# A change to a kernel

A Trainium2 kernel in Tile for eight cores. Each change is traced through the code before it is run; then its result is given, and at the end why.

## The inputs

From the reference program:

~~~python
D_MODEL = 1024
BATCH = 1
SEQ = 1024
DEPTH = 1
HEAD_DIM = 64
N_ATTN_HEADS = 8
N_KV_HEADS = 2
GQA_RATIO = N_ATTN_HEADS // N_KV_HEADS
ATTN_WIDTH = N_ATTN_HEADS * HEAD_DIM
KV_WIDTH = N_KV_HEADS * HEAD_DIM
CONV_GROUPS = 8
CONV_WIDTH = D_MODEL - ATTN_WIDTH
CONV_K = 3
CMP_BLOCK = 32
CMP_STRIDE = 16
CMP_HIDDEN = 256
SEL_BLOCK = 64
N_SELECT = 16
WINDOW = 512
Q_BLOCK = 64
SEL_FORCE = 1.0e6
REL_BUCKETS = 32
REL_MAX_DIST = 1024
D_FF = 4 * D_MODEL
N_MOD = 6
EPS = 1e-6
NEG = -1e30
IN_SIZES = [ATTN_WIDTH] + [KV_WIDTH] * 6 + [3 * N_ATTN_HEADS] + [CONV_WIDTH] * 3
IN_COLS = sum(IN_SIZES)
IN_OFFSETS = [int(v) for v in np.cumsum(IN_SIZES)[:-1]]
kernel_name = "hymba_nsa_shortconv_adaln_layer"
_first_inputs = setup_float32
_narrow_inputs = setup_float32
~~~

The reference program's inputs, by name, type and shape, before any split over the cores:

~~~text
x: bfloat16 [1, 1024, 1024]
c: bfloat16 [1, 1024]
w_in: bfloat16 [1, 1024, 2840]
q_norm: bfloat16 [1, 64]
k_norm: bfloat16 [1, 64]
cmp_pe_k: bfloat16 [1, 32, 64]
cmp_w1_k: bfloat16 [1, 2048, 256]
cmp_w2_k: bfloat16 [1, 256, 64]
cmp_pe_v: bfloat16 [1, 32, 64]
cmp_w1_v: bfloat16 [1, 2048, 256]
cmp_w2_v: bfloat16 [1, 256, 64]
rel_bias: bfloat16 [32, 8]
conv_w: bfloat16 [1, 3, 512]
w_out: bfloat16 [1, 1024, 1024]
norm1: bfloat16 [1, 1024]
norm2: bfloat16 [1, 1024]
w_ada: bfloat16 [1, 1024, 6144]
b_ada: bfloat16 [1, 6144]
w_ff1: bfloat16 [1, 1024, 4096]
w_ff2: bfloat16 [1, 4096, 1024]
~~~

## The kernel

This version passes the check below. Parts that the changes do not touch are left out, as marked.

~~~python
import numpy as np
import ml_dtypes
import concourse.bass as bass
import concourse.tile as tile
from concourse import mybir
BF = mybir.dt.bfloat16
F32 = mybir.dt.float32
AF = mybir.ActivationFunctionType
ALU = mybir.AluOpType
AX = mybir.AxisListType
CORES = ("core_a", "core_b", "hbm")
GROUPS = [list(range(8))]
# ... lines 13 to 15 left out
BIG = 1e30
# ... lines 17 to 32 left out
def kernel(tc, ins, outs):
    nc = tc.nc
    with tc.sbuf_pool(name="keep", bufs=1) as keep, tc.sbuf_pool(name="area", bufs=1) as area, \
            tc.psum_pool(name="pb", bufs=2) as pb, tc.psum_pool(name="pm", bufs=4) as pm, \
            tc.manual_schedule():
        body(tc, nc, ins, outs[0][0], keep, area, pb, pm)
def body(tc, nc, ins, out, keep, area, pb, pm):
    dve, act, pool, pe, sp = nc.vector, nc.scalar, nc.gpsimd, nc.tensor, nc.sync
    BLK = 16384
    REST = 9 * BLK
    def at(name, shape, dt, off, bufs=1):
        return area.tile(shape, dt, name=name, tag=name, offset=off, bufs=bufs)
    def ps():
        return pm.tile([128, 512], F32, name="mm", tag="mm")
    def psb():
        return pm.tile([128, 8, 128], BF, name="mmb", tag="mm")
    def big():
        return pb.tile([128, 1024], F32, name="big", tag="big")
    def dep(frm, to, why):
        tc.add_manual_dep(frm.ins, to.ins.name,
                          mybir.DependencyInfo(mybir.DependencyClass.Sync, mybir.DependencyReason.DATA), reason=why)
    def exchange(dst, src, **pattern):
        with tc.collective(replica_groups=GROUPS, shared_outs=[dst], sems=1) as cc:
            inc = cc.remote_dma_broadcast_einops(dst, src, remote_sem=cc.sems[0], **pattern)
            trig = cc.triggers[-1]
            cc.wait_inc(cc.sems[0], inc, acquire=[dst])
        return trig
    GATHER = "R p f -> S p R f"
    def keep_warm(n, w, src):
        p = ps()
        for _ in range(n):
            pe.matmul(p[:], lhsT=w, rhs=src, start=True, stop=True)
    act.preload_act_table_set("natural_log_exp_and_others")
    ident = keep.tile([128, 128], BF, name="ident")
    flip = keep.tile([128, 128], BF, name="flip")
    flipf = keep.tile([128, 128], F32, name="flipf")
    ones = keep.tile([128, 128], BF, name="ones")
    blk = keep.tile([128, 128], BF, name="blk")
    eps = keep.tile([128, 1], F32, name="eps")
    rb = keep.tile([33, 1], BF, name="rb")
    rows2 = keep.tile([37, 128], BF, name="rows2")
    valid = keep.tile([128, 1], F32, name="valid")
    pool.memset(ident[:], 1.0)
    pool.affine_select(out=ident[:], in_=ident[:], compare_op=ALU.is_equal, fill=0.0, base=0,
                       pattern=[[-1, 128]], channel_multiplier=1)
    pool.memset(flip[:], 1.0)
    pool.affine_select(out=flip[:], in_=flip[:], compare_op=ALU.is_equal, fill=0.0, base=-127,
                       pattern=[[1, 128]], channel_multiplier=1)
    pool.memset(valid[:], 1.0)
    pool.affine_select(out=valid[:], in_=valid[:], compare_op=ALU.is_ge, fill=0.0, base=96,
                       pattern=[[0, 1]], channel_multiplier=-1)
    dve.memset(eps[:], EPS)
    dve.memset(rb[:], 1.0)
    dve.memset(rows2[:], 0.0)
    dve.memset(ones[:], 1.0)
# ... lines 88 to 90 left out
    qs = at("qs", [128, 1024], BF, REST)
    qw = at("qw", [128, 1024], BF, REST + 2048)
    kT = at("kT", [128, 8, 128], BF, REST + 4096)
    vs = at("vs", [128, 8, 128], BF, REST + 6144)
    vw = at("vw", [128, 8, 128], BF, REST + 8192)
    M = at("M", [128, 1920], BF, REST + 10240)
    Mw = at("Mw", [128, 640], BF, REST + 14080)
    mixT = at("mixT", [128, 8, 128], BF, REST + 15360)
    kcT = at("kcT", [128, 64], BF, REST + 17408)
    vc = at("vc", [64, 64], BF, REST + 17536)
    zT = at("zT", [128, 1026], BF, 3 * BLK + 8320)
    dve.memset(qs[64:128, :], 0.0)
    dve.memset(qw[0:64, :], 0.0)
    dve.memset(zT[64:128, 0:2], 0.0)
    dve.memset(kcT[:], 0.0)
    pool.memset(vs[:, :, 64:128], 0.0)
    pool.memset(vw[:, :, 64:128], 0.0)
    cT = keep.tile([128, 1], BF, name="cT")
    sp.dma_start(out=cT[:], in_=ins["c"][:, :].rearrange("o p -> p o"))
    xo = at("xo", [128, 1024], BF, 14336)
    sp.dma_start(out=xo[:], in_=ins["x"][0])
    wada = ins["w_ada"][0]
    wadaA = at("wadaA", [128, 2048], BF, 0)
# ... lines 114 to 131 stand in the diff
    silu = keep.tile([128, 4], F32, name="silu")
    siluc = keep.tile([128, 1], BF, name="siluc")
    dve.tensor_scalar_max(silu[:, 3:4], cT[:], -80.0)
    act.activation(silu[:, 0:1], silu[:, 3:4], AF.Exp, scale=-1.0)
    dve.tensor_scalar_add(silu[:, 1:2], silu[:, 0:1], 1.0)
    dve.reciprocal(silu[:, 2:3], silu[:, 1:2])
    dve.tensor_mul(siluc[:], silu[:, 2:3], cT[:])
    xh = at("xh", [128, 1024], BF, 7 * BLK)
    xhT = at("xhT", [128, 8, 128], BF, 7 * BLK + 2048)
    junk = at("junk", [128, 512], BF, 7 * BLK + 4096)
    junk2 = at("junk2", [128, 512], BF, 7 * BLK + 5120)
    stat = keep.tile([128, 4], F32, name="stat")
    dve.tensor_tensor_reduce(out=junk[:], in0=xo[:, 0:512], in1=xo[:, 0:512], scale=1.0, scalar=0.0, op0=ALU.mult,
                             op1=ALU.add, accum_out=stat[:, 0:1])
    act.activation(junk2[:], xo[:, 512:1024], AF.Square, accum_out=stat[:, 1:2])
    dve.tensor_add(stat[:, 2:3], stat[:, 0:1], stat[:, 1:2])
    act.activation(stat[:, 3:4], stat[:, 2:3], AF.Ln, scale=1.0 / 1024, bias=eps[:])
    act.activation(stat[:, 3:4], stat[:, 3:4], AF.Exp, scale=-0.5)
    dve.tensor_scalar_mul(xh[:], xo[:], stat[:, 3:4])
    def mod_matvec(w, n):
        p = ps()
        for j in range(n):
            pe.matmul(p[:, j:j + 1], lhsT=w[:, j * 128:(j + 1) * 128], rhs=siluc[:], start=True, stop=True)
        part = keep.tile([128, n], F32, name=f"part{n}")
        allp = keep.tile([128, 8, n], F32, name=f"allp{n}")
        dve.tensor_copy(part[:], p[:, 0:n])
        return part, allp
# ... lines 159 to 192 stand in the diff
    wr = wkv[:, :, 0:256].rearrange("p k (a c) -> p k a c", a=2)
    def regroup(kh):
        for g in range(2):
            for j, w in enumerate((wk, wr)):
                dve.tensor_copy(wg[:, kh, j, g, :].rearrange("p k (a c) -> p k a c", a=2),
                                w[:, kh, :, g * 64:(g + 1) * 64])
    regroup(slice(0, 4))
    L = 2048
    row = at("row", [1, L], BF, 8192)
    strip_dram = nc.dram_tensor("strip_dram", [L], BF)
    for h in range(2):
        p = big()
# ... lines 205 to 216 stand in the diff
            dve.tensor_scalar(out=hTo[:, k, :], in0=xhT[:, k, :], scalar1=a1[:, k:k + 1], scalar2=modA[:, k:k + 1],
                              op0=ALU.mult, op1=ALU.add)
        else:
# ... lines 220 to 227 stand in the diff
    ksq = at("ksq", [128, 256], BF, 7 * BLK + 12288)
    krs = at("krs", [128, 256], F32, 7 * BLK + 12800)
    for g in range(2):
        for k in range(8):
            pe.matmul(kn[:, g * 128:(g + 1) * 128], lhsT=wg[:, k, 0, g, :], rhs=hTo[:, k, :], start=k == 0, stop=k == 7)
    act.activation(ksq[:], kn[:, 0:256], AF.Square)
    for g in range(2):
        for k in range(8):
            pe.matmul(raw[:, g * 128:(g + 1) * 128], lhsT=wg[:, k, 1, g, :], rhs=hTo[:, k, :], start=k == 0, stop=k == 7)
    p = ps()
    pe.matmul(p[:, 0:256], lhsT=blk[:], rhs=ksq[:], start=True, stop=True)
    for a in range(2):
        for k in range(8):
            o = 384 + 256 * a
            pe.matmul(nat[:, a * 128:(a + 1) * 128], lhsT=hTo[:, k, :], rhs=wkv[:, k, o:o + 128],
# ... lines 243 to 257 stand in the diff
            d = sp.dma_start(out=w1[b * 64:(b + 1) * 64, l:l + 16, :],
                             in_=ins[nm_][0].rearrange("(l d) h -> d l h", d=64)[:, l:l + 16, :])
            dep(d, kv_trigger, "prefetch behind the k/v exchange")
    w2k = at("w2k", [128, 2, 64], BF, 6 * BLK + 8192)
    w2v = at("w2v", [128, 2, 64], BF, 6 * BLK + 8448)
    sp.dma_start(out=w2k[:], in_=ins["cmp_w2_k"][0].rearrange("(a p) d -> p a d", p=128))
    sp.dma_start(out=w2v[:], in_=ins["cmp_w2_v"][0].rearrange("(a p) d -> p a d", p=128))
    wadaB = at("wadaB", [128, 4096], BF, 6 * BLK)
    sp.dma_start(out=wadaB[:], in_=wada[:, 2048:6144])
    wout = at("wout", [128, 8, 1024], BF, 8 * BLK)
    for h in range(2):
# ... lines 269 to 359 stand in the diff
    kAn = kA[:].rearrange("p s (n r) -> p (s n) r", r=16)
# ... lines 361 to 387 stand in the diff
    hv = at("hv", [128, 4, 64], F32, 6 * BLK + 11264)
    kcs = keep.tile([128, 66], F32, name="kcs")
# ... lines 390 to 411 stand in the diff
            for a in range(2):
                pe.matmul(p[0:63, b * 64:(b + 1) * 64], lhsT=hT[:, b, a, 0:63], rhs=w2[:, a, :],
                          start=a == 0, stop=a == 1)
        held["kv"] = p
        act.activation(kcs[0:63, 0:64], p[0:63, 0:64], AF.Square, accum_out=kcs[0:63, 64:65])
        act.activation(kcs[0:63, 65:66], kcs[0:63, 64:65], AF.Ln, scale=1.0 / 64, bias=eps[0:63])
        act.activation(kcs[0:63, 65:66], kcs[0:63, 65:66], AF.Exp, scale=-0.5)
        dve.tensor_copy(vc[0:63, :], p[0:63, 64:128])
        dve.tensor_scalar_mul(kcn[0:63, :], p[0:63, 0:64], kcs[0:63, 65:66])
    def compress_turn():
        tv = psb()
        pe.transpose(tv[0:64, 0, 0:63], kcn[0:63, :], ident[0:63, 0:63])
        dve.tensor_scalar_mul(kcT[0:64, 0:63], tv[0:64, 0, 0:63], gcol[0:64, :])
    oc = at("oc", [64, 1024], BF, REST + 48000)
    T1 = at("T1", [128, 8, 64], F32, REST + 42880)
    Pc = at("Pc", [128, 8, 64], BF, REST + 44928)
    PT = at("PT", [64, 1024], BF, REST + 45952)
    cst = keep.tile([128, 3, 8], F32, name="cst")
    t1 = T1[:, :, 0:63]
    def compressed_scores():
        sc = ps()
        for qt in range(8):
            pe.matmul(sc[:, qt * 64:qt * 64 + 63], lhsT=qs[:, qt * 128:(qt + 1) * 128], rhs=kcT[:, 0:63],
                      start=True, stop=True)
        for qt in range(8):
            u0 = 927 - 128 * qt
# ... lines 438 to 451 stand in the diff
            pe.matmul(pt[0:63, i * 128:(i + 1) * 128], lhsT=Pc[:, 4 * h + i, 0:63], rhs=flip[:], start=True, stop=True)
        (dve.tensor_copy if h else act.copy)(PT[0:63, h * 512:(h + 1) * 512], pt[0:63, :])
    def compressed_values(h):
        o = ps()
        pe.matmul(o[lo, :], lhsT=vc[0:63, :], rhs=PT[0:63, h * 512:(h + 1) * 512], start=True, stop=True)
        (dve.tensor_copy if h else act.copy)(oc[:, h * 512:(h + 1) * 512], o[lo, :])
    def spans(qt):
        nk = (qt + 1) * 128
        nw = min(qt + 1, 5) * 128
        return nk, nw, nk - nw
# ... lines 462 to 486 stand in the diff
        dve.tensor_tensor_reduce(out=dst, in0=s, in1=m, scale=1.0, scalar=3.0e38, op0=ALU.add,
                                 op1=ALU.min, accum_out=nm[:, b:b + 1])
    def probs(qt):
        P = at("P", [128, 1664], BF, REST + 31104, bufs=2)
        den = keep.tile([128, 2], F32, name="den", tag="den", bufs=2)
        return P, den
    def exps(qt, sc, P, den, b):
        nk, nw, k0 = spans(qt)
        S, nm, br = sc
        sl = (slice(640, 640 + nk), slice(0, nw))[b]
        act.activation(P[:, sl], S[:, sl], AF.Exp, scale=-1.0, bias=nm[:, b:b + 1], accum_out=den[:, b:b + 1])
    def weights(qt, den):
        dg = at("dg", [128, 2, 128], BF, REST + 41856, bufs=2)
        wgt = keep.tile([128, 2], F32, name="wgt", tag="wgt", bufs=2)
        dve.reciprocal(wgt[:], den[:])
        dve.tensor_mul(wgt[:], wgt[:], gates[:, qt, 1:3])
        for b in range(2):
            pool.tensor_scalar_mul(dg[:, b, :], flip[:], wgt[:, b:b + 1])
        return dg
    def groups(qt, P, dg):
        nk, nw, k0 = spans(qt)
        blocks = [(P[:, 640 + kt * 128:768 + kt * 128], dg[:, 0, :], vs[:, kt, :]) for kt in range(qt + 1)]
        blocks += [(P[:, kt * 128:(kt + 1) * 128], dg[:, 1, :], vw[:, k0 // 128 + kt, :]) for kt in range(nw // 128)]
        return [blocks[i:i + 4] for i in range(0, len(blocks), 4)]
    def turn(grp):
        pt = ps()
        for i, (pp, w, v) in enumerate(grp):
            pe.matmul(pt[:, i * 128:(i + 1) * 128], lhsT=pp, rhs=w, start=True, stop=True)
        return pt
    def evac(grp, pt, engine):
        pts = at("pts", [128, 512], BF, REST + 37760, bufs=4)
        n = len(grp) * 128
        (act.copy if engine == 0 else dve.tensor_copy)(pts[:, 0:n], pt[:, 0:n])
        return pts
    def accumulate(o, grp, pts, first, last):
        for i, (pp, w, v) in enumerate(grp):
# ... lines 523 to 624 stand in the diff
            compressed_turn(0)
            compressed_turn(1)
            compressed_values(0)
            compressed_values(1)
        if qt == 7:
            mix_lo = mixT[lo, 0:ADDED, :].rearrange("p a b -> p (a b)")
            dve.tensor_add(mix_lo, mix_lo, oc[:, 0:ADDED * 128])
            dve.tensor_add(mixT[lo, qt, :], o[lo, 0:128], oc[:, qt * 128:(qt + 1) * 128])
    w_ff1 = ins["w_ff1"][0].rearrange("(k p) n -> p k n", p=128)
    w_ff2 = ins["w_ff2"][0].rearrange("(h p) n -> p h n", p=128)
    wff1, wff2, stream = [], [], []
    def paced(d):
        if len(stream) >= 2:
            dep(d, stream[-2], "keep the queue short for the exchanges")
        stream.append(d)
    for j in range(4):
        t = at(f"wff1_{j}", [128, 8, 1024], BF, (1 + j) * BLK)
        wff1.append(t)
        for i in range(2):
            paced(sp.dma_start(out=t[:, :, i * 512:(i + 1) * 512],
                               in_=w_ff1[:, :, j * 1024 + i * 512:j * 1024 + (i + 1) * 512]))
    for j, b in enumerate((0, 5, 6, 7)):
        t = at(f"wff2_{j}", [128, 32, 256], BF, b * BLK)
        wff2.append(t)
        for i in range(2):
            paced(sp.dma_start(out=t[:, i * 16:(i + 1) * 16, :],
                               in_=w_ff2[:, i * 16:(i + 1) * 16, j * 256:(j + 1) * 256]))
    mixin = keep.tile([128, 8, 128], BF, name="mixin")
    exchange(mixin[:], mixT[:], rearrange="R p S f -> S p R f")
    a2 = keep.tile([128, 8], F32, name="a2")
    mod_sum(allpB, 32, modB, 16)
    dve.scalar_tensor_tensor(out=a2[:], in0=modB[:, 16:24], scalar=1.0, in1=vec[:, 56:64], op0=ALU.add, op1=ALU.mult)
    dg2 = []
    for d in range(8):
        t = at("dg2", [128, 128], BF, REST + 45952, bufs=8)
        pool.tensor_scalar_mul(t[:], ident[:], modB[:, 24 + d:25 + d])
        dg2.append(t)
# ... lines 662 to 669 left out
    keep_warm(8, ident[:], wout[:, 0, 0:512])
    for h in range(2):
        mo = ps()
# ... lines 673 to 676 left out
        for d in range(4 * h, 4 * h + 4):
            dve.scalar_tensor_tensor(out=x1T[:, d, :], in0=mo[:, (d % 4) * 128:(d % 4 + 1) * 128],
                                     scalar=modB[:, d:d + 1], in1=xTo[:, d, :], op0=ALU.mult, op1=ALU.add)
            act.activation(sq[:, d, :], x1T[:, d, :], AF.Square)
    pool.tensor_copy(x1b[:], x1T[:])
    p = ps()
    for d in range(8):
        pe.matmul(p[:, 0:128], lhsT=ones[:], rhs=sq[:, d, :], start=d == 0, stop=d == 7)
    act.activation(r2[:], p[:, 0:128], AF.Ln, scale=1.0 / 1024, bias=eps[:])
    act.activation(r2[:], r2[:], AF.Exp, scale=-0.5)
    for d in range(8):
        dve.scalar_tensor_tensor(out=hn[:, d, :], in0=x1T[:, d, :], scalar=a2[:, d:d + 1], in1=r2[:],
                                 op0=ALU.mult, op1=ALU.mult)
        act.activation(h2[:, d, :], hn[:, d, :], AF.Identity, bias=modB[:, 8 + d:9 + d])
    for gi in range(8):
        p = ps()
# ... lines 693 to 701 left out
    gp = big()
    for d in range(8):
        pe.matmul(gp[:, d * 128:(d + 1) * 128], lhsT=ones[:], rhs=dg2[d][:], start=True, stop=True)
    act.copy(g2bc[:], gp[:])
    tv = psb()
# ... lines 707 to 711 left out
    with tc.collective(replica_groups=GROUPS, shared_outs=[y[:] for y in yr], sems=len(chunks)) as cc:
        incs = []
        for (c0, n), y, sem in zip(chunks, yr, cc.sems):
            cs = slice(c0, c0 + n)
# ... lines 716 to 723 left out
            incs.append(cc.remote_dma_broadcast_einops(y[:], ys[:, 0:n], remote_sem=sem, repeat=GATHER))
        for y, sem, inc in zip(yr, cc.sems, incs):
            cc.wait_inc(sem, inc, acquire=[y[:]])
    for (c0, n), y in zip(chunks, yr):
        sp.dma_start(out=out.rearrange("(r p) d -> p r d", p=128)[:, :, c0:c0 + n], in_=y[:])
~~~

## The check

Each version is built for the chip and then run in the instruction-level simulator with its race detector on. The run must end, and the outputs must be finite and agree with the reference within bounds. A version can fail by a data race, a semaphore race, a deadlock, NaN or inf, wrong values, a read of memory that it has not written, or a refusal by the build. The simulator fills memory that was never written with NaN and refuses most reads of bytes that still belong to an earlier tile. Tile gives a tile its slot at its first write; tiles of one tag take their slots in the order in which the code first writes them, while other ready work may be reordered; a deadlock over slots is found when the kernel is built.

## Change 1, to the kernel above

~~~diff
--- before.py
+++ after.py
@@ -114,18 +114,18 @@
     sp.dma_start(out=wadaA[:, 0:1024], in_=wada[:, 0:1024])
     sp.dma_start(out=wadaA[:, 1024:2048], in_=wada[:, 1024:2048])
     w_in_k = ins["w_in"][0].rearrange("(k p) c -> p k c", p=128)
+    rows = keep.tile([64, 128], BF, name="rows")
+    sp.dma_start(out=rows[0:48, :], in_=ins["b_ada"][:, :].rearrange("o (a b) -> (o a) b", b=128))
+    sp.dma_start(out=rows[48:56, :], in_=ins["norm1"][:, :].rearrange("o (a b) -> (o a) b", b=128))
+    sp.dma_start(out=rows[56:64, :], in_=ins["norm2"][:, :].rearrange("o (a b) -> (o a) b", b=128))
     wkv = at("wkv", [128, 8, 768], BF, BLK)
     sp.dma_start(out=wkv[:, 0:4, :], in_=w_in_k[:, 0:4, 512:1280])
-    rows = keep.tile([64, 128], BF, name="rows")
-    pool.dma_start(out=rows[0:48, :], in_=ins["b_ada"][:, :].rearrange("o (a b) -> (o a) b", b=128))
-    pool.dma_start(out=rows[48:56, :], in_=ins["norm1"][:, :].rearrange("o (a b) -> (o a) b", b=128))
-    pool.dma_start(out=rows[56:64, :], in_=ins["norm2"][:, :].rearrange("o (a b) -> (o a) b", b=128))
-    sp.dma_start(out=wkv[:, 4:8, :], in_=w_in_k[:, 4:8, 512:1280])
-    pid_sp = sp.partition_id()
-    pid_dve = dve.partition_id()
     sp.dma_start(out=rb[0:32, :], in_=ins["rel_bias"][:, :])
     oh = at("oh", [33, 2048], BF, 4096)
     sp.dma_start(out=oh[:], in_=nc.inline_tensor(bucket_table(), name="bucket_table")[:, :])
+    sp.dma_start(out=wkv[:, 4:8, :], in_=w_in_k[:, 4:8, 512:1280])
+    pid_sp = sp.partition_id()
+    sp.dma_start(out=rows2[34:37, 64:128], in_=ins["conv_w"][0][:, bass.ds(pid_sp * 64, 64)])
     vec = keep.tile([128, 64], F32, name="vec")
     modA = keep.tile([128, 16], F32, name="modA")
     modB = keep.tile([128, 32], F32, name="modB")
@@ -159,34 +159,28 @@
     def mod_sum(allp, n, dst, off):
         s = keep.tile([128, n], F32, name=f"psum{n}")
         dve.tensor_reduce(out=s[:], in_=allp[:].rearrange("p r j -> p j r"), axis=AX.X, op=ALU.add)
-        dve.tensor_add(dst[:], s[:], vec[:, off:off + n])
+        return dve.tensor_add(dst[:], s[:], vec[:, off:off + n])
     partA, allpA = mod_matvec(wadaA, 16)
     xall = at("xall", [128, 8, 8, 128], BF, 2 * BLK)
     xallf = xall[:].rearrange("p r k t -> p r (k t)")
-    tp = psb()
-    for k in range(8):
-        pe.transpose(tp[:, k, :], xh[:, k * 128:(k + 1) * 128], ident[:])
-    tv = psb()
-    pe.transpose(tv[:, 0, 0:64], rows[:], ident[0:64, 0:64])
-    act.copy(xhT[:, 0:5, :], tp[:, 0:5, :])
-    dve.tensor_copy(xhT[:, 5:8, :], tp[:, 5:8, :])
+    for h in range(2):
+        tp = psb()
+        for k in range(4 * h, 4 * h + 4):
+            pe.transpose(tp[:, k % 4, :], xh[:, k * 128:(k + 1) * 128], ident[:])
+        (dve.tensor_copy if h else act.copy)(xhT[:, 4 * h:4 * h + 4, :], tp[:, 0:4, :])
     with tc.collective(replica_groups=GROUPS, shared_outs=[allpA[:], xallf], sems=2) as cc:
         inc_a = cc.remote_dma_broadcast_einops(allpA[:], partA[:], remote_sem=cc.sems[0], repeat=GATHER)
         inc_x = cc.remote_dma_broadcast_einops(xallf, xhT[:].rearrange("p k t -> p (k t)"), remote_sem=cc.sems[1],
                                                repeat=GATHER)
         cc.wait_inc(cc.sems[0], inc_a, acquire=[allpA[:]])
         cc.wait_inc(cc.sems[1], inc_x, acquire=[xallf])
-    wq = at("wq", [128, 8, 260], BF, 3 * BLK)
-    for s_, off in enumerate((0, 1304, 1816, 2328)):
-        sp.dma_start(out=wq[:, :, s_ * 64:(s_ + 1) * 64], in_=w_in_k[:, :, bass.ds(pid_sp * 64 + off, 64)])
-    with nc.allow_non_contiguous_dma(reason="three gate columns"):
-        sp.dma_start(out=wq[:, :, 256:259], in_=w_in_k[:, :, bass.ds(pid_sp * 3 + 1280, 3)])
     for dst, src in ((rows2[0:32, 0:64], ins["cmp_pe_k"][0]), (rows2[0:32, 64:128], ins["cmp_pe_v"][0])):
         pool.dma_start(out=dst, in_=src)
     for h in range(2):
         pool.dma_start(out=rows2[32:33, h * 64:(h + 1) * 64], in_=ins["q_norm"][:, :])
         pool.dma_start(out=rows2[33:34, h * 64:(h + 1) * 64], in_=ins["k_norm"][:, :])
-    sp.dma_start(out=rows2[34:37, 64:128], in_=ins["conv_w"][0][:, bass.ds(pid_sp * 64, 64)])
+    tv = psb()
+    pe.transpose(tv[:, 0, 0:64], rows[:], ident[0:64, 0:64])
     dve.tensor_copy(vec[:], tv[:, 0, 0:64])
     wg = at("wg", [128, 8, 2, 2, 128], BF, 8 * BLK)
     wk = wkv[:, :, 256:768].rearrange("p k (a c) -> p k a c", a=2)
@@ -205,12 +199,18 @@
         for q in range(2):
             o = h * 1024 + q * 512
             pe.matmul(p[0:1, q * 512:(q + 1) * 512], lhsT=rb[:], rhs=oh[:, o:o + 512], start=True, stop=True)
-        act.copy(row[:, h * 1024:(h + 1) * 1024], p[0:1, :])
+        (dve.tensor_copy if h else act.copy)(row[:, h * 1024:(h + 1) * 1024], p[0:1, :])
     sp.dma_start(out=strip_dram.ap().rearrange("(p l) -> p l", l=L), in_=row[:])
     a1 = keep.tile([128, 8], F32, name="a1")
     hTo = at("hTo", [128, 8, 128], BF, 12288)
     b1 = keep.tile([128, 8], BF, name="b1")
-    mod_sum(allpA, 16, modA, 0)
+    summed = mod_sum(allpA, 16, modA, 0)
+    wq = at("wq", [128, 8, 260], BF, 3 * BLK)
+    def load_wq(s_, off):
+        return sp.dma_start(out=wq[:, :, 4 + s_ * 64:68 + s_ * 64], in_=w_in_k[:, :, bass.ds(pid_sp * 64 + off, 64)])
+    dep(load_wq(0, 0), summed, "behind the token exchange")
+    with nc.allow_non_contiguous_dma(reason="three gate columns"):
+        sp.dma_start(out=wq[:, :, 1:4], in_=w_in_k[:, :, bass.ds(pid_sp * 3 + 1280, 3)])
     dve.scalar_tensor_tensor(out=a1[:], in0=modA[:, 8:16], scalar=1.0, in1=vec[:, 48:56], op0=ALU.add, op1=ALU.mult)
     for k in range(8):
         if k % 3 != 2:
@@ -220,8 +220,10 @@
             act.activation(hTo[:, k, :], xhT[:, k, :], AF.Identity, scale=a1[:, k:k + 1], bias=modA[:, k:k + 1])
     regroup(slice(4, 8))
     keep_warm(6, ident[:], junk[:])
-    send = at("send", [128, 2, 384], BF, BLK + 12288)
-    recv = at("recv", [128, 8, 2, 384], BF, 4 * BLK)
+    send = at("send", [128, 8, 384], BF, 4 * BLK + 6144)
+    send4 = send[:].rearrange("p (g s) f -> p g s f", g=2)
+    recv = at("recv", [128, 8, 384], BF, 4 * BLK)
+    kv1 = at("kv1", [128, 2, 256], BF, BLK + 12288)
     kn = ps()
     raw = ps()
     nat = ps()
@@ -243,15 +245,21 @@
                       start=k == 0, stop=k == 7)
     act.activation(krs[:], p[:, 0:256], AF.Ln, scale=1.0 / 64, bias=eps[:])
     act.activation(krs[:], krs[:], AF.Exp, scale=-0.5)
-    dve.tensor_copy(send[:, :, 128:256], raw[:, 0:256].rearrange("p (g t) -> p g t", g=2))
-    dve.tensor_mul(send[:, :, 0:128], kn[:, 0:256].rearrange("p (g t) -> p g t", g=2),
+    act.copy(kv1[:, :, 128:256], raw[:, 0:256].rearrange("p (g t) -> p g t", g=2))
+    dve.tensor_copy(send4[:, :, :, 128:256], kv1[:, :, 128:256].unsqueeze(2).to_broadcast([128, 2, 4, 128]))
+    for g in range(2):
+        act.copy(send4[:, g, :, 256:384].rearrange("p s (a c) -> p s a c", a=2),
+                 nat[:, 0:256].rearrange("p (a g c) -> p g a c", a=2, g=2)[:, g].unsqueeze(1)
+                 .to_broadcast([128, 4, 2, 64]))
+    dve.tensor_mul(kv1[:, :, 0:128], kn[:, 0:256].rearrange("p (g t) -> p g t", g=2),
                    krs[:].rearrange("p (g t) -> p g t", g=2))
-    act.copy(send[:, :, 256:384].rearrange("p g (a c) -> p a g c", a=2),
-             nat[:, 0:256].rearrange("p (a g c) -> p a g c", a=2, g=2))
+    packed = dve.tensor_copy(send4[:, :, :, 0:128], kv1[:, :, 0:128].unsqueeze(2).to_broadcast([128, 2, 4, 128]))
     b1c = at("b1c", [128, 8, 128], BF, BLK + 13824)
-    kv_trigger = exchange(recv[:].rearrange("p r g f -> p r (g f)"), send[:].rearrange("p g f -> p (g f)"),
-                          repeat=GATHER)
-    sp.dma_start(out=M[:], in_=bass.AP(strip_dram.ap().tensor, 0, [[1, 128], [1, 1920]]))
+    kv_trigger = exchange(recv[:], send[:], rearrange="R p S f -> S p R f")
+    d = sp.dma_start(out=M[:], in_=bass.AP(strip_dram.ap().tensor, 0, [[1, 128], [1, 1920]]))
+    dep(d, packed, "behind the k/v exchange")
+    for s_, off in enumerate((1304, 1816, 2328)):
+        load_wq(s_ + 1, off)
     w1 = at("w1", [128, 32, 256], BF, 5 * BLK)
     for l in range(0, 32, 16):
         for b, nm_ in enumerate(("cmp_w1_k", "cmp_w1_v")):
@@ -269,91 +277,97 @@
         sp.dma_start(out=wout[h * 64:(h + 1) * 64],
                      in_=ins["w_out"][0][h * 512:(h + 1) * 512, :].rearrange("(c p) n -> p c n", p=64))
     wqs = at("wqs", [128, 8, 260], BF, 3 * BLK + 4160)
-    for k in range(8):
-        dve.tensor_scalar_mul(wqs[:, k, 0:259], wq[:, k, 0:259], a1[:, k:k + 1])
+    GATE, QC, BU = slice(1, 4), slice(4, 132), slice(132, 260)
+    dve.tensor_mul(wqs[:, :, 1:68], wq[:, :, 1:68], a1[:].unsqueeze(2).to_broadcast([128, 8, 67]))
     dve.tensor_copy(b1[:], modA[:, 0:8])
-    dve.tensor_copy(b1c[:], modA[:, 0:8].unsqueeze(2).to_broadcast([128, 8, 128]))
-    dve.tensor_copy(flipf[:], flip[:])
-    xTo = keep.tile([128, 8, 128], BF, name="xTo")
-    tx = psb()
-    for k in range(8):
-        pe.transpose(tx[:, k, :], xo[:, k * 128:(k + 1) * 128], ident[:])
-    act.copy(xTo[:], tx[:])
-    keep_warm(10, ident[:], junk[:])
-    p = ps()
-    for j in range(2):
-        for k in range(8):
-            pe.matmul(p[:, j:j + 1], lhsT=wq[:, k, j * 128:(j + 1) * 128], rhs=b1[:, k:k + 1],
-                      start=k == 0, stop=k == 7)
-    for k in range(8):
-        pe.matmul(p[:, 2:5], lhsT=b1c[:, k, :], rhs=wq[:, k, 256:259], start=k == 0, stop=k == 7)
-    bias = keep.tile([128, 5], F32, name="bias")
-    dve.tensor_copy(bias[:], p[:, 0:5])
+    pool.tensor_copy(b1c[:], modA[:, 0:8].unsqueeze(2).to_broadcast([128, 8, 128]))
+    pool.tensor_copy(flipf[:], flip[:])
+    lo, hi = slice(0, 64), slice(64, 128)
+    bias = keep.tile([128, 4], F32, name="bias")
+    biasB = keep.tile([128, 2], F32, name="biasB")
     vecs = keep.tile([128, 37], F32, name="vecs")
-    tv = psb()
-    pe.transpose(tv[:, 0, 0:37], rows2[:], ident[0:37, 0:37])
-    dve.tensor_copy(vecs[:], tv[:, 0, 0:37])
-    peT = keep.tile([128, 32], BF, name="peT")
-    dve.tensor_copy(peT[:], vecs[:, 0:32])
-    gcol = keep.tile([128, 1], F32, name="gcol")
-    dve.scalar_tensor_tensor(out=gcol[:], in0=vecs[:, 32:33], scalar=-0.125, in1=vecs[:, 33:34],
-                             op0=ALU.mult, op1=ALU.mult)
-    dgc = keep.tile([128, 3, 64], BF, name="dgc")
-    for j in range(3):
-        dve.tensor_scalar_mul(dgc[64:128, j, :], ident[64:128, 64:128], vecs[64:128, 34 + j:35 + j])
     uT = at("uT", [128, 1024], BF, 3 * BLK + 10400)
     rsq = at("rsq", [64, 1024], F32, 7 * BLK + 6144)
     sqq = at("sqq", [64, 1024], BF, 7 * BLK + 10240)
-    lo, hi = slice(0, 64), slice(64, 128)
+    bT = at("bT", [64, 1024], BF, 3 * BLK + 12448)
     def tiles(ap):
         return ap.rearrange("p (t j) -> p t j", j=128)
-    def part_of(a, b):
-        return recv[:, :, bass.ds(g, 1), a:b].squeeze(2)
-    proj = []
-    def project(h, c0):
-        if c0 == 0:
-            proj.append(big())
-        ab = proj[h]
-        for _ in range(1):
-            for k in range(8):
-                pe.matmul(ab[:, 4 * c0:4 * c0 + 512], lhsT=wqs[:, k, c0:c0 + 128], rhs=xall[:, 4 * h:4 * h + 4, k, :],
-                          start=k == 0, stop=k == 7)
-    def norm_a(h):
-        cs = slice(h * 512, (h + 1) * 512)
-        act.activation(sqq[:, cs], proj[h][lo, 0:512], AF.Square, bias=bias[lo, 0:1])
-        act.activation(uT[hi, cs], proj[h][hi, 512:1024], AF.Identity, bias=bias[hi, 1:2])
-    def norm_b(h):
-        cs = slice(h * 512, (h + 1) * 512)
+    def half(h):
+        return slice(h * 512, (h + 1) * 512)
+    def project(c0, c1, h, o=0):
         p = ps()
-        pe.matmul(p[lo, :], lhsT=ones[lo, 0:64], rhs=sqq[:, cs], start=True, stop=True)
-        act.activation(rsq[:, cs], p[lo, :], AF.Ln, scale=1.0 / 64, bias=eps[lo])
-        act.activation(rsq[:, cs], rsq[:, cs], AF.Exp, scale=-0.5)
-    def make_z(h):
-        zs = slice(2 + h * 512, 2 + (h + 1) * 512)
-        cs = slice(h * 512, (h + 1) * 512)
-        dve.scalar_tensor_tensor(out=zT[hi, zs], in0=proj[h][hi, 0:512], scalar=bias[hi, 0:1], in1=uT[hi, cs],
-                                 op0=ALU.add, op1=ALU.mult)
-    def make_q(h):
-        cs = slice(h * 512, (h + 1) * 512)
-        dve.scalar_tensor_tensor(out=tiles(qs[lo, cs]), in0=tiles(proj[h][lo, 0:512])[:, :, ::-1],
+        for k in range(8):
+            pe.matmul(p[o:o + c1 - c0, :], lhsT=wqs[:, k, c0:c1], rhs=xall[:, 4 * h:4 * h + 4, k, :],
+                      start=k == 0, stop=k == 7)
+        return p
+    def norm_q(h, p):
+        act.activation(sqq[:, half(h)], p[lo, :], AF.Square, bias=bias[lo, 0:1])
+        n = ps()
+        pe.matmul(n[lo, :], lhsT=ones[lo, 0:64], rhs=sqq[:, half(h)], start=True, stop=True)
+        act.activation(rsq[:, half(h)], n[lo, :], AF.Ln, scale=1.0 / 64, bias=eps[lo])
+        act.activation(rsq[:, half(h)], rsq[:, half(h)], AF.Exp, scale=-0.5)
+    def make_q(h, p):
+        cs = half(h)
+        dve.scalar_tensor_tensor(out=tiles(qs[lo, cs]), in0=tiles(p[lo, :])[:, :, ::-1],
                                  scalar=bias[lo, 0:1], in1=tiles(rsq[:, cs])[:, :, ::-1], op0=ALU.add, op1=ALU.mult)
         dve.tensor_copy(qw[hi, cs], qs[lo, cs])
+    def make_bu(h, p):
+        act.activation(uT[hi, half(h)], p[hi, :], AF.Identity, bias=biasB[hi, 1:2])
+        act.activation(bT[:, half(h)], p[lo, :], AF.Identity, bias=biasB[lo, 1:2])
+    def make_z(h, p):
+        dve.scalar_tensor_tensor(out=zT[hi, 2 + h * 512:514 + h * 512], in0=p[hi, :], scalar=biasB[hi, 0:1],
+                                 in1=uT[hi, half(h)], op0=ALU.add, op1=ALU.mult)
     def conv(h):
         p = ps()
         for j in range(3):
             pe.matmul(p[lo, :], lhsT=dgc[hi, j, :], rhs=zT[hi, h * 512 + j:h * 512 + j + 512],
                       start=j == 0, stop=j == 2)
-        return p
-    bT = at("bT", [64, 1024], BF, 3 * BLK + 12448)
-    def make_b(h):
-        act.activation(bT[:, h * 512:(h + 1) * 512], proj[h][lo, 512:1024], AF.Identity, bias=bias[lo, 1:2])
-    def conv_gate(h, p):
-        dve.tensor_mul(mixT[hi, 4 * h:4 * h + 4, :].rearrange("p a b -> p (a b)"), p[lo, :],
-                       bT[:, h * 512:(h + 1) * 512])
-    g = pid_dve // 4
-    dve.tensor_scalar_mul(kT[:], part_of(0, 128), gcol[:])
-    dve.tensor_copy(vs[:, :, 0:64], part_of(256, 320))
-    dve.tensor_copy(vw[:, :, 0:64], part_of(320, 384))
+        dve.tensor_mul(mixT[hi, 4 * h:4 * h + 4, :].rearrange("p a b -> p (a b)"), p[lo, :], bT[:, half(h)])
+    p = ps()
+    for k in range(8):
+        pe.matmul(p[lo, 0:1], lhsT=wq[:, k, 4:68], rhs=b1[:, k:k + 1], start=k == 0, stop=k == 7)
+    for k in range(8):
+        pe.matmul(p[:, 1:4], lhsT=b1c[:, k, :], rhs=wq[:, k, GATE], start=k == 0, stop=k == 7)
+    dve.tensor_copy(bias[lo, 0:1], p[lo, 0:1])
+    dve.tensor_copy(bias[:, 1:4], p[:, 1:4])
+    q0 = project(4, 68, 0)
+    norm_q(0, q0)
+    xTo = keep.tile([128, 8, 128], BF, name="xTo")
+    tx = psb()
+    for k in range(8):
+        pe.transpose(tx[:, k, :], xo[:, k * 128:(k + 1) * 128], ident[:])
+    pg = ps()
+    for t in range(8):
+        for k in range(8):
+            pe.matmul(pg[:, t * 3:t * 3 + 3], lhsT=xall[:, t, k, :], rhs=wqs[:, k, GATE], start=k == 0, stop=k == 7)
+    gates = keep.tile([128, 8, 3], F32, name="gates")
+    graw = keep.tile([128, 24], F32, name="graw")
+    make_q(0, q0)
+    act.copy(xTo[:], tx[:])
+    dve.tensor_add(gates[:], pg[:, 0:24].rearrange("p (t j) -> p t j", j=3),
+                   bias[:, 1:4].unsqueeze(1).to_broadcast([128, 8, 3]))
+    dve.tensor_scalar_max(gates[:], gates[:], -80.0)
+    act.activation(gates[:], gates[:], AF.Exp, scale=-1.0)
+    tv = psb()
+    pe.transpose(tv[:, 0, 0:37], rows2[:], ident[0:37, 0:37])
+    dve.tensor_copy(vecs[:], tv[:, 0, 0:37])
+    gcol = keep.tile([128, 1], F32, name="gcol")
+    dve.scalar_tensor_tensor(out=gcol[:], in0=vecs[:, 32:33], scalar=-0.125, in1=vecs[:, 33:34],
+                             op0=ALU.mult, op1=ALU.mult)
+    dve.tensor_scalar_add(gates[:], gates[:], 1.0)
+    dve.reciprocal(graw[:], gates[:].rearrange("p t j -> p (t j)"))
+    pf = ps()
+    pe.matmul(pf[:, 0:24], lhsT=flipf[:], rhs=graw[:], start=True, stop=True)
+    dve.tensor_copy(gates[:].rearrange("p t j -> p (t j)"), pf[:, 0:24])
+    dve.tensor_mul(gates[:, 0, 0:1], gates[:, 0, 0:1], valid[:])
+    peT = keep.tile([128, 32], BF, name="peT")
+    dve.tensor_copy(peT[:], vecs[:, 0:32])
+    dgc = keep.tile([128, 3, 64], BF, name="dgc")
+    for j in range(3):
+        pool.tensor_scalar_mul(dgc[64:128, j, :], ident[64:128, 64:128], vecs[64:128, 34 + j:35 + j])
+    dve.tensor_scalar_mul(kT[:], recv[:, :, 0:128], gcol[:])
+    pool.tensor_copy(vs[:, :, 0:64], recv[:, :, 256:320])
+    pool.tensor_copy(vw[:, :, 0:64], recv[:, :, 320:384])
     kTf = kT[:].rearrange("p s f -> p (s f)")
     kA = at("kA", [128, 8, 128], BF, 4 * BLK + 12288)
     kB = at("kB", [128, 8, 128], BF, 4 * BLK + 14336)
@@ -361,27 +375,19 @@
     kBn = kB[:].rearrange("p s (n r) -> p (s n) r", r=16)
     def compress_in(b):
         dst = (kA, kB)[b]
-        dve.tensor_add(dst[:].rearrange("p s (n r) -> p s n r", r=16),
-                       part_of(128, 256).rearrange("p s (n r) -> p s n r", r=16),
-                       peT[:, 16 * b:16 * b + 16].unsqueeze(1).unsqueeze(1).to_broadcast([128, 8, 8, 16]))
-    compress_in(0)
-    compress_in(1)
-    dve.tensor_copy(Mw[:], M[:, 384:1024])
-    pool.affine_select(out=Mw[:, 0:128], in_=Mw[:, 0:128], compare_op=ALU.is_ge, fill=BIG, base=-128,
-                       pattern=[[1, 128]], channel_multiplier=1)
-    gates = keep.tile([128, 8, 3], F32, name="gates")
-    graw = keep.tile([128, 24], F32, name="graw")
+        pool.tensor_add(dst[:].rearrange("p s (n r) -> p s n r", r=16),
+                        recv[:, :, 128:256].rearrange("p s (n r) -> p s n r", r=16),
+                        peT[:, 16 * b:16 * b + 16].unsqueeze(1).unsqueeze(1).to_broadcast([128, 8, 8, 16]))
     hps = []
-    def compress_mm(l0, l1):
+    def compress_mm(b, a):
         if not hps:
-            hps.extend([ps(), ps()])
-        for a in range(2):
-            for l in range(l0, l1):
-                src = kAn[:, 0:63, l] if l < 16 else kBn[:, 1:64, l - 16]
-                for b in range(2):
-                    r = slice(64 * b, 64 * b + 64)
-                    pe.matmul(hps[b][:, a * 64:a * 64 + 63], lhsT=w1[r, l, a * 128:(a + 1) * 128], rhs=src[r],
-                              start=l == 0, stop=l == 31)
+            hps.append(ps())
+        r = slice(64 * b, 64 * b + 64)
+        o = (2 * b + a) * 64
+        for l in range(32):
+            src = kAn[:, 0:63, l] if l < 16 else kBn[:, 1:64, l - 16]
+            pe.matmul(hps[0][:, o:o + 63], lhsT=w1[r, l, a * 128:(a + 1) * 128], rhs=src[r],
+                      start=l == 0, stop=l == 31)
     hT = at("hT", [128, 2, 2, 64], BF, 6 * BLK + 8704)
     hx = at("hx", [128, 4, 64], F32, 6 * BLK + 9216)
     hu = at("hu", [128, 4, 64], F32, 6 * BLK + 10240)
@@ -390,22 +396,21 @@
     kcn = keep.tile([128, 64], BF, name="kcn")
     held = {}
     def gelu_copy():
-        for b in range(2):
-            act.copy(hx[:, 2 * b:2 * b + 2, 0:63], hps[b][:, 0:128].rearrange("p (a n) -> p a n", a=2)[:, :, 0:63])
+        act.copy(hx[:, :, 0:63], hps[0][:, 0:256].rearrange("p (a n) -> p a n", a=4)[:, :, 0:63])
     def gelu_square():
         act.activation(hu[:, :, 0:63], hx[:, :, 0:63], AF.Square)
     def gelu_poly():
         x_, u_ = hx[:, :, 0:63], hu[:, :, 0:63]
-        dve.tensor_scalar(out=u_, in0=u_, scalar1=0.044715, scalar2=1.0, op0=ALU.mult, op1=ALU.add)
-        dve.tensor_mul(u_, u_, x_)
-        dve.tensor_scalar_max(u_, u_, -26.0)
+        pool.tensor_scalar(out=u_, in0=u_, scalar1=0.044715, scalar2=1.0, op0=ALU.mult, op1=ALU.add)
+        pool.tensor_mul(u_, u_, x_)
+        pool.tensor_scalar_max(u_, u_, -26.0)
     def gelu_sigmoid():
         u_, v_ = hu[:, :, 0:63], hv[:, :, 0:63]
         act.activation(v_, u_, AF.Exp, scale=-1.5957691216057308)
         act.activation(v_, v_, AF.Ln, bias=1.0)
         act.activation(v_, v_, AF.Exp, scale=-1.0)
     def gelu_out():
-        dve.tensor_mul(hT[:].rearrange("p b a n -> p (b a) n")[:, :, 0:63], hv[:, :, 0:63], hx[:, :, 0:63])
+        pool.tensor_mul(hT[:].rearrange("p b a n -> p (b a) n")[:, :, 0:63], hv[:, :, 0:63], hx[:, :, 0:63])
     def compress_out():
         p = ps()
         for b, w2 in enumerate((w2k, w2v)):
@@ -438,14 +443,14 @@
             dve.tensor_tensor_reduce(out=T1[:, qt, 0:63], in0=sc[:, qt * 64:qt * 64 + 63], in1=M[:, u0:u0 + 993:16],
                                      scale=1.0, scalar=3.0e38, op0=ALU.add, op1=ALU.min,
                                      accum_out=cst[:, 0, qt:qt + 1])
-        dve.tensor_sub(t1, t1, cst[:, 0, :].unsqueeze(2).to_broadcast([128, 8, 63]))
+        pool.tensor_sub(t1, t1, cst[:, 0, :].unsqueeze(2).to_broadcast([128, 8, 63]))
     def compressed_exp():
         act.activation(t1, t1, AF.Exp, scale=-1.0)
     def compressed_norm():
         dve.tensor_reduce(out=cst[:, 1, :], in_=t1, axis=AX.X, op=ALU.add)
         dve.reciprocal(cst[:, 2, :], cst[:, 1, :])
         dve.tensor_mul(cst[:, 2, :], cst[:, 2, :], gates[:, :, 0])
-        dve.tensor_mul(Pc[:, :, 0:63], t1, cst[:, 2, :].unsqueeze(2).to_broadcast([128, 8, 63]))
+        pool.tensor_mul(Pc[:, :, 0:63], t1, cst[:, 2, :].unsqueeze(2).to_broadcast([128, 8, 63]))
     def compressed_turn(h):
         pt = ps()
         for i in range(4):
@@ -462,25 +467,23 @@
     def products(qt):
         nk, nw, k0 = spans(qt)
         qcol = slice(qt * 128, (qt + 1) * 128)
-        if qt < 2:
-            sp_ = ps()
-            s1, s2 = sp_[:, 0:256], sp_[:, 256:512]
-        elif qt < 4:
-            sp_ = big()
-            s1, s2 = sp_[:, 0:512], sp_[:, 512:1024]
+        if qt < 4:
+            s1 = big()
+            s2 = s1[:, 512:1024]
         else:
             s1, s2 = big(), big()
-        for o in range(0, nk, 512):
-            e = min(nk, o + 512)
-            pe.matmul(s1[:, o:e], lhsT=qs[:, qcol], rhs=kTf[:, o:e], start=True, stop=True)
-        for o in range(0, nw, 512):
-            e = min(nw, o + 512)
-            pe.matmul(s2[:, o:e], lhsT=qw[:, qcol], rhs=kTf[:, k0 + o:k0 + e], start=True, stop=True)
         nm = keep.tile([128, 2], F32, name="nm", tag="nm", bufs=2)
         S = at("S", [128, 1664], F32, REST + 17792, bufs=2)
         m0 = (7 - qt) * 128
         return S, nm, ((S[:, 640:640 + nk], s1[:, 0:nk], M[:, m0:1024]),
                        (S[:, 0:nw], s2[:, 0:nw], Mw[:] if qt >= 4 else M[:, m0:1024]))
+    def product_mm(qt, sc, b):
+        nk, nw, k0 = spans(qt)
+        qcol = slice(qt * 128, (qt + 1) * 128)
+        dst, n, o0, q = ((sc[2][0][1], nk, 0, qs), (sc[2][1][1], nw, k0, qw))[b]
+        for o in range(0, n, 512):
+            e = min(n, o + 512)
+            pe.matmul(dst[:, o:e], lhsT=q[:, qcol], rhs=kTf[:, o0 + o:o0 + e], start=True, stop=True)
     def shift(sc, b):
         S, nm, br = sc
         dst, s, m = br[b]
@@ -523,102 +526,116 @@
             pe.matmul(o[:, 0:128], lhsT=v, rhs=pts[:, i * 128:(i + 1) * 128], start=first and i == 0,
                       stop=last and i == len(grp) - 1)
     ADDED = 7
-    project(0, 0)
-    project(0, 128)
-    norm_a(0)
-    make_z(0)
-    pg = ps()
-    for t in range(8):
+    sc = {}
+    def score(qt, b):
+        if b == 0:
+            sc[qt] = products(qt)
+        product_mm(qt, sc[qt], b)
+    Ps, dens, dgs = {}, {}, {}
+    def soft(qt, b):
+        if b == 0:
+            Ps[qt], dens[qt] = probs(qt)
+        exps(qt, sc[qt], Ps[qt], dens[qt], b)
+    for qt in range(2):
+        score(qt, 0)
+        score(qt, 1)
+    shift(sc[0], 0)
+    shift(sc[0], 1)
+    soft(0, 0)
+    soft(0, 1)
+    score(2, 0)
+    score(2, 1)
+    shift(sc[1], 0)
+    shift(sc[1], 1)
+    dgs[0] = weights(0, dens[0])
+    for k in range(8):
+        dve.tensor_scalar_mul(wqs[:, k, 68:260], wq[:, k, 68:260], a1[:, k:k + 1])
+    compress_in(0)
+    compress_in(1)
+    p = ps()
+    for j in range(2):
         for k in range(8):
-            pe.matmul(pg[:, t * 3:t * 3 + 3], lhsT=xall[:, t, k, :], rhs=wqs[:, k, 256:259], start=k == 0, stop=k == 7)
-    norm_b(0)
-    make_q(0)
-    make_b(0)
-    dve.tensor_add(gates[:], pg[:, 0:24].rearrange("p (t j) -> p t j", j=3),
-                   bias[:, 2:5].unsqueeze(1).to_broadcast([128, 8, 3]))
-    dve.tensor_scalar_max(gates[:], gates[:], -80.0)
-    act.activation(gates[:], gates[:], AF.Exp, scale=-1.0)
-    project(1, 0)
-    sc = products(0)
-    shift(sc, 0)
-    shift(sc, 1)
-    P, den = probs(0)
-    exps(0, sc, P, den, 0)
-    exps(0, sc, P, den, 1)
-    sc = products(1)
-    dve.tensor_scalar_add(gates[:], gates[:], 1.0)
-    dve.reciprocal(graw[:], gates[:].rearrange("p t j -> p (t j)"))
-    shift(sc, 0)
-    shift(sc, 1)
-    project(1, 128)
-    norm_a(1)
-    pf = ps()
-    pe.matmul(pf[:, 0:24], lhsT=flipf[:], rhs=graw[:], start=True, stop=True)
-    dve.tensor_copy(gates[:].rearrange("p t j -> p (t j)"), pf[:, 0:24])
-    dve.tensor_mul(gates[:, 0, 0:1], gates[:, 0, 0:1], valid[:])
-    dg = weights(0, den)
-    make_z(1)
+            pe.matmul(p[:, j:j + 1], lhsT=wq[:, k, 4 + j * 128:132 + j * 128], rhs=b1[:, k:k + 1],
+                      start=k == 0, stop=k == 7)
+    dve.tensor_copy(biasB[:], p[:, 0:2])
     for qt in range(8):
-        grps = groups(qt, P, dg)
+        grps = groups(qt, Ps[qt], dgs[qt])
         n = len(grps)
-        eng = [0, 1, 0, 0][:n]
-        nxt = None
+        pt, pts = [], []
+        pt.append(turn(grps[0]))
+        if qt < 6:
+            shift(sc[qt + 2], 0)
+        if qt < 7:
+            soft(qt + 1, 0)
+        if n > 1:
+            pt.append(turn(grps[1]))
+        pts.append(evac(grps[0], pt[0], 0))
+        if n > 1:
+            pts.append(evac(grps[1], pt[1], 1))
+        if qt == 0:
+            q1 = project(4, 132, 1)
+            score(3, 0)
+            score(3, 1)
+        elif qt < 5:
+            score(qt + 3, 0)
         if qt == 6:
             compressed_exp()
+            compressed_norm()
         if qt < 6:
-            nxt = products(qt + 2)
-            shift(nxt, 0)
-            shift(nxt, 1)
+            shift(sc[qt + 2], 1)
         if qt < 7:
-            P, den = probs(qt + 1)
-            exps(qt + 1, sc, P, den, 0)
-            exps(qt + 1, sc, P, den, 1)
-        sc = nxt
+            soft(qt + 1, 1)
+        if qt == 0:
+            norm_q(1, q1)
+            make_q(1, q1)
+            dve.tensor_copy(Mw[:], M[:, 384:1024])
         if qt == 2:
+            compress_mm(0, 0)
+            compress_mm(0, 1)
+        if qt == 3:
             gelu_square()
-        if qt == 3:
-            gelu_sigmoid()
         if qt == 4:
-            compress_out()
-        if qt == 6:
-            compressed_norm()
-        pts = []
-        pt = [turn(grps[0])]
-        pts.append(evac(grps[0], pt[0], eng[0]))
-        if n > 1:
-            pt.append(turn(grps[1]))
-            pts.append(evac(grps[1], pt[1], eng[1]))
+            compress_turn()
         o = ps()
         accumulate(o, grps[0], pts[0], True, n == 1)
+        if n > 2:
+            pt.append(turn(grps[2]))
+            pts.append(evac(grps[2], pt[2], 0))
+        if n > 1:
+            accumulate(o, grps[1], pts[1], False, n == 2)
+        if 1 <= qt < 5:
+            score(qt + 3, 1)
+        if n > 3:
+            pt.append(turn(grps[3]))
+            pts.append(evac(grps[3], pt[3], 1))
         for i in range(2, n):
-            pt.append(turn(grps[i]))
-            pts.append(evac(grps[i], pt[i], eng[i]))
-            accumulate(o, grps[i - 1], pts[i - 1], False, False)
-        if n > 1:
-            accumulate(o, grps[n - 1], pts[n - 1], False, True)
+            accumulate(o, grps[i], pts[i], False, i == n - 1)
         if qt < 7:
-            dg = weights(qt + 1, den)
+            dgs[qt + 1] = weights(qt + 1, dens[qt + 1])
         if qt < ADDED:
             act.copy(mixT[lo, qt, :], o[lo, 0:128])
         if qt == 0:
-            norm_b(1)
-            make_q(1)
-            make_b(1)
-            c0 = conv(0)
-            c1 = conv(1)
-            conv_gate(0, c0)
-            conv_gate(1, c1)
+            pool.affine_select(out=Mw[:, 0:128], in_=Mw[:, 0:128], compare_op=ALU.is_ge, fill=BIG, base=-128,
+                               pattern=[[1, 128]], channel_multiplier=1)
+            make_bu(1, project(132, 260, 1))
+            make_z(1, q1)
         if qt == 1:
-            compress_mm(0, 32)
+            make_bu(0, project(132, 260, 0))
+            make_z(0, project(68, 132, 0, 64))
+        if qt == 2:
+            compress_mm(1, 0)
+            compress_mm(1, 1)
             gelu_copy()
+        if qt == 3:
+            gelu_poly()
+            gelu_sigmoid()
+            gelu_out()
+            conv(0)
+            compress_out()
+        if qt == 4:
+            conv(1)
             partB, allpB = mod_matvec(wadaB, 32)
             exchange(allpB[:], partB[:], repeat=GATHER)
-        if qt == 2:
-            gelu_poly()
-        if qt == 3:
-            gelu_out()
-        if qt == 4:
-            compress_turn()
         if qt == 5:
             compressed_scores()
         if qt == 6:
~~~

### Trace

1. The hunks in order.
 - Loads: `rows` and `rb`/`oh` move on the SP queue, `conv_w` loads early into `rows2[34:37, 64:128]`, and `pid_dve` goes.
 - `mod_sum` returns its add; the `xh` transposes use two `tp` tiles (tag mm); the `rows` transpose moves after the first collective.
 - `row` is copied by two engines; `wq` is laid out as pad, gates 1:4, streams 4:260; its first load gets a dep on `summed`, and the load of `M` one on `packed`.
 - `send` becomes [128,8,384] at 4*BLK+6144, `recv` [128,8,384] at 4*BLK, `kv1` at BLK+12288; the k/v exchange uses `rearrange`.
 - Projection is split by column range; `biasB` is new; `GATE` and `BU` slices; several ops move to `pool`.
 - `hps` shrinks from two banks to one; gelu, `tensor_sub` and `Pc` move to `pool`.
 - `products` splits into allocation and `product_mm`; the main loop is re-pipelined over big (2 slots), mm (4 slots), `S`, `P`, `pts`, `dg`.

2. Early loads. `rows2` is memset by `dve.memset(rows2[:], 0.0)` before the new `conv_w` DMA, so Tile orders them. `rows` is filled at 0:48, 48:56 and 56:64, all 64 rows, before the transpose. `dve.tensor_copy(vec[:], ...)` precedes `summed`, which reads `vec`. Each `tp` writes slots 0 to 3 through `k % 4`, and only `tp[:, 0:4, :]` is read; h=1 fills `xhT` 4:8. All bytes have a writer.

3. Could the new SP waits form a cycle? `load_wq(0, 0)` waits on `summed`, which needs the first collective and `rows`, both ahead of it. `M` waits on `packed`, which needs `wg`, `hTo`, `krs` and `kv1`. None depends on an SP load issued after `M`, and the later `wq` streams are first read by `wqs[:, k, 68:260]` and `biasB`. No cycle.

4. Addresses. `wkv` is 8·768·2 = 12288 bytes, ending at BLK+12288; `kv1` takes 1024 to BLK+13312; `b1c` starts at +13824. `recv` is 8·384·2 = 6144 bytes, `send` the same to 4*BLK+12288, exactly where `kA` starts. Nothing overlaps.

5. Does each core receive its own group? `send4` views the destination axis as (g s) with s=4, so slots 0 to 3 carry group 0 and 4 to 7 group 1, which equals the old `pid_dve // 4` choice. Columns 0:128, 128:256 and 256:384 each fill all eight slots: two broadcasts on DVE, and `nat` per g on ACT. `nat` as p g a c, taken at g, gives [128,2,64], broadcast to [128,4,2,64]. The pattern `R p S f -> S p R f` is the one `mixin` uses with the same rank, and `recv` is indexed by sender R. `kT`, `vs`, `vw` and `compress_in` read the matching columns.

6. `wq` columns. Streams sit at 4, 68, 132, 196 and end at 260; gates are 1:4. Column 0 is never written; is it read? `wqs[:, :, 1:68]` starts at 1, `project` starts at 4, 68 or 132, `GATE` at 1. It is not read. `bias[hi, 0]` is also unwritten, but `norm_q` and `make_q` read `bias[lo, 0:1]` and gates read 1:4. `biasB` is filled whole by `p[:, 0:2]`. Stream meaning holds: p[hi] of 4:132 is stream 1304 (also reached by `project(68, 132, 0, 64)` at rows 64:128), and 132:260 gives 1816 on lo and 2328 on hi.

7. Pool operands. `b1c`, `flipf`, `vs`, `vw`, `kA`, `kB`, `hu`, `hT`, `T1`, `Pc`, `dgc` and their inputs are all SBUF; PSUM reads nearby, such as `hps`, `sc`, `pg` and `nat`, stay on ACT or DVE. Cross-core Pool ordering needs semaphores, which Tile emits.

8. Big slots. Scores 0 and 1 take both. Both shifts of 0 precede `score(2, ·)`; both shifts of 1 precede `score(3, ·)`. At qt=1, `score(4, 0)` takes slot of 2, whose shifts ended at qt=0; `score(4, 1)` follows `shift(sc[3], 1)`. At qt=4, `score(7, 0)` follows `shift(sc[6], 0)` and `score(7, 1)` follows `shift(sc[6], 1)`. Every reuse has its release earlier in code, so no slot deadlock. `S[qt+2]` is first written after both `soft(qt, ·)` of the previous trip; `P` and `dg` alternate likewise.

9. Mm slots, four. Gate setup: p, q0, n, tx, then pg reuses p after the bias copies, tv follows n or q0, both drained earlier in program order. Trip qt=0: pt0, q1, n, o, then the project tile, with pt0 drained; q1 is freed by `make_z(1, q1)`. Trip 2: `hps` is held over pt/o only. Trip 7: four groups; pt0 and pt1 are evacuated before o, pt2, pt3. Each wait is met by earlier work.

10. `hps` is one bank for both row halves: b=0 uses `w1` rows 0:64, b=1 rows 64:128. The Trainium skill's PSUM page states that TensorE writes from different row tiles into one bank collide if simultaneous. Can they be? At qt=2 the two b=0 calls come mid-trip; then `accumulate` of two groups (K=128) and `score(5, 1)` (K=128) are issued, and only then `compress_mm(1, ·)`. The TensorE page gives MATMULs starting and ending in program order; whole-array matmuls stand between the halves, so they do not overlap. Each column group also completes 32 steps before the next `start` clears the bits, so no partial sum is lost.

11. Values ready in time. `make_q(0)` covers query tiles 0 to 3, enough for `score(3)`; `make_q(1)` at qt=0 precedes `score(4)` at qt=1. `Mw` is copied and masked at qt=0, first read by `shift(sc[4], 0)` at qt=2. z(1) lands at qt=0, z(0) at qt=1, `conv(0)` at qt=3, `conv(1)` at qt=4. `kcT` at qt=4 precedes `compressed_scores` at qt=5. `gates` is complete before `weights(0, ...)`. `conv` writes `mixT[hi]` before the exchange.

12. Weighing: no hunk leaves an unwritten read, an open wait or an illegal engine. The riskiest new access is the shared `hps` bank across row tiles, closed by the K=128 `accumulate` and `score(5, 1)` matmuls between the halves. What remains is the builder's handling of the broadcast patterns and of that bank. The forecast is a pass.

Verdict before the run: it passes the check (chance of passing: 80 in 100).

### Result

The version failed with a data race.

~~~text
concourse.bass_interp.WorkerRaceCondition: Worker process crashed during simulation: 1 (exit code 1), 2 (exit code 1), 3 (exit code 1), 4 (exit code 1), 5 (exit code 1), 6 (exit code 1), 7 (exit code 1), 8 (exit code 1)
Worker 1 raised bass_rust.PsumBankConflict: PSUM bank conflict (core 0): PE WRITE(mm_726) and the earlier PE WRITE(mm_726) both use PSUM bank 4, partitions 0-31, and nothing orders them: the earlier instruction is PE instruction #655 and engine PE is only synchronized with PE instructions through #523. PSUM collision: two Tensor Engine matmuls from different row tiles (stationary operands at SBUF partitions 0 and 64, tiling mode 64x128) write the same PSUM bank quadrant (partitions 0-127 and 0-127) without ordering. The PE array runs different row tiles of one tiling mode concurrently; on trn2 [cut]
Prior Instruction I-790 :  PE Matmult out=[dt.float32@mm_726_set+64:[[512, 128], [1, 63]]] in=[dt.bfloat16@kB_521_set+31:[[1024, 64], [16, 63]], dt.bfloat16@w1_358_set+8064:[[8192, 64], [1, 128]]] start_tensor_calc=False stop_tensor_calc=True tile_size=(64, 128) tile_position=(0, 0) ldweights=False  layer=timed_kernel
Current Instruction I-807 :  PE Matmult out=[dt.float32@mm_726_set+128:[[512, 128], [1, 63]]] in=[dt.bfloat16@kA_520_set+65536:[[1024, 64], [16, 63]], dt.bfloat16@w1_358_set+524288:[[8192, 64], [1, 128]]] start_tensor_calc=True stop_tensor_calc=False tile_size=(64, 128) tile_position=(64, 0) ldweights=False  layer=timed_kernel
Prior Instruction Traceback:
File "kernel.py", line 38, in kernel
body(tc, nc, ins, outs[0][0], keep, area, pb, pm)
File "kernel.py", line 594, in body
compress_mm(0, 1)
File "kernel.py", line 389, in compress_mm
pe.matmul(hps[0][:, o:o + 63], lhsT=w1[r, l, a * 128:(a + 1) * 128], rhs=src[r],
Current
~~~

## Trying a fix

Step 10 took queue order as enough; it is not. The message names two unordered PE writes to mm_726, bank 4, from row tiles 0 and 64; its hardware explanation is cut. The prior I-790 writes at +64 from `kB` with `w1` offset 8064 = 31·256+128: `compress_mm(0, 1)`, last step. The current I-807 writes at +128 from partition 64: `compress_mm(1, 0)`, first step. PE is #655 at the former but synchronized only through #523, so the matmuls of `accumulate` and `score(5, 1)` between them supply no completion wait. The change set this off with the single `hps.append(ps())` and `o = (2 * b + a) * 64`. A repair can give each row half its own bank. Allocating the second at `compress_mm(1, 0)` keeps the split schedule and needs no wait inside PE; `gelu_copy` must then read both. No other printed tile mixes row tiles.

~~~diff
--- before.py
+++ after.py
@@ -381,11 +381,11 @@
     hps = []
     def compress_mm(b, a):
-        if not hps:
+        if len(hps) == b:
             hps.append(ps())
         r = slice(64 * b, 64 * b + 64)
-        o = (2 * b + a) * 64
+        o = a * 64
         for l in range(32):
             src = kAn[:, 0:63, l] if l < 16 else kBn[:, 1:64, l - 16]
-            pe.matmul(hps[0][:, o:o + 63], lhsT=w1[r, l, a * 128:(a + 1) * 128], rhs=src[r],
+            pe.matmul(hps[b][:, o:o + 63], lhsT=w1[r, l, a * 128:(a + 1) * 128], rhs=src[r],
                       start=l == 0, stop=l == 31)
     hT = at("hT", [128, 2, 2, 64], BF, 6 * BLK + 8704)
@@ -397,5 +397,6 @@
     held = {}
     def gelu_copy():
-        act.copy(hx[:, :, 0:63], hps[0][:, 0:256].rearrange("p (a n) -> p a n", a=4)[:, :, 0:63])
+        for b in range(2):
+            act.copy(hx[:, 2 * b:2 * b + 2, 0:63], hps[b][:, 0:128].rearrange("p (a n) -> p a n", a=2)[:, :, 0:63])
     def gelu_square():
         act.activation(hu[:, :, 0:63], hx[:, :, 0:63], AF.Square)
~~~

Each bank now takes matmuls from one row tile only, and both are drained by `gelu_copy`. The risk is one more mm tile: trip 2 writes pt0, pt1, hps[0], o and then hps[1], which reuses the slot of pt0 after its evacuation, so four slots suffice. `hx` keeps its order b, a. The first message may hide another fault in this large change, such as in the new k/v exchange or the Pool work, which keeps the chance below certainty. Chance of passing: 85 in 100.

The patched version passed the check.

The run confirms that a bank for each row half removes the reported conflict, and it shows no second fault behind it; the patched version was not run on a chip. The patch cures the fault and adds no wait between the halves. A second bank was not the only possible repair: the rule also allows one shared bank if TensorE waits for `compress_mm(0, 1)` to complete before it starts `compress_mm(1, 0)`. It gives up the single shared `hps` bank: a second mm slot is held until `gelu_copy`, which again needs two copies. No other printed place needs the same mending.

## Why change 1 failed

The rule that decides the case is on the Trainium skill's PSUM page: different row tiles may not access one bank at the same time, and software must synchronize them. Tile adds nothing beyond queue order between two TensorE accesses to one bank of one tile. Before the change the removed `hps.extend([ps(), ps()])` and `hps[b]` protected these lines, so even interleaved halves never shared a bank.

On a chip the harm is unclear. Eight full-array matmuls stand between the pair in the code: six from `accumulate` and two from `score(5, 1)`. The TensorE page says matmuls start and complete in program order, which makes an overlap unlikely. The PSUM page still asks for synchronization, the message's trn2 clause is cut, and no chip run is shown.

The trace in hindsight. Step 10 went wrong. It found the exact bank and both row halves, then closed with "whole-array matmuls stand between the halves, so they do not overlap". It assumed that program order on TensorE counts as ordering between row tiles. The printed code makes TensorE wait for nothing that depends on `compress_mm(0, 1)` before `compress_mm(1, 0)`: nothing reads `hps[0]` until `gelu_copy()`, after both. Comparing with the removed lines would have shown what the change gave up.

Step 12 repeated the false closure in "closed by the K=128 `accumulate` and `score(5, 1)` matmuls" and forecast a pass, though it ranked this bank as the riskiest new access. The counts in step 10 hold: two groups at qt=2, and one column group finished before the next `start`. Step 11 has a harmless slip: `shift(sc[4], 0)` takes `M`, and `Mw` is first read by `shift(sc[4], 1)` in the same trip, still after its copy and mask. The patched version passed, so no second fault showed, and the trace alleged none.

To carry over. When a change merges PSUM tiles, list the stationary operands' start partitions of every matmul that writes the merged bank; if two row tiles of one tiling mode meet there in one bank quadrant, look for a wait or an explicit drain between them rather than program order on TensorE.
